# A change to a kernel

A Trainium2 kernel in raw Bass. Each change is traced through the code before it is run; then its result is given, and at the end why.

## The inputs

From the reference program:

~~~python
D_MODEL = 1024
BATCH = 1
SEQ = 1024
DEPTH = 2
CTX_LEN = 256
GRID_W = 64
HEAD_DIM = 64
ATTN_WIDTH = D_MODEL // 2
SGU_WIDTH = D_MODEL // 4
FOURIER_WIDTH = D_MODEL // 4
MIX_WIDTH = ATTN_WIDTH + SGU_WIDTH + FOURIER_WIDTH
N_Q_HEADS = ATTN_WIDTH // HEAD_DIM
N_KV_HEADS = N_Q_HEADS // 4
KV_WIDTH = N_KV_HEADS * HEAD_DIM
SGU_HEAD_DIM = 64
N_SGU_HEADS = SGU_WIDTH // SGU_HEAD_DIM
FOURIER_GROUP_DIM = 64
N_FOURIER_GROUPS = FOURIER_WIDTH // FOURIER_GROUP_DIM
IN_WIDTH = ATTN_WIDTH + 2 * KV_WIDTH + 2 * SGU_WIDTH + FOURIER_WIDTH
Q_END = ATTN_WIDTH
K_END = Q_END + KV_WIDTH
V_END = K_END + KV_WIDTH
U_END = V_END + SGU_WIDTH
G_END = U_END + SGU_WIDTH
WINDOW = 128
BLOCK = 128
CHUNK = 128
D_FF = 4 * D_MODEL
ROPE_THETA = 10000.0
EPS = 1e-6
NEG_INF = -1e30
DEPTH_2 = 1
ROPE_THETA_2 = 500000.0
NORM_EPS = 1e-6
NEG_BIG = -1e30
MLA_HEADS = 8
MLA_NOPE_DIM = 64
MLA_ROPE_DIM = 32
MLA_V_DIM = 64
MLA_Q_RANK = 384
MLA_KV_RANK = 256
Q_BLOCK = 128
DIL_HEADS = 8
def setup_inputs(seed=0):
    out = dict(first_inputs(seed))
    for name, value in second_inputs(seed + 1).items():
        if name != "x":
            out[name + "_2"] = value
    return out
def setup_inputs(seed=0):
    import zlib
    import numpy as np
    out = dict(_drawn_inputs(seed))
    spreads = {}
    factors = {'g_pre_mix': 2.87,
     'sink': 64.0,
     'b_sgu': 6.63,
     'g_sgu': 8.0,
     'g_mix': 2.857,
     'g_post_ff': 2.704,
     'b_ada_2': 4.94,
     'g_mix_2': 8.0,
     'g_q_2': 8.0,
     'w_uq_2': 4.547,
     'g_kv_2': 8.0,
     'g_ffn_2': 6.761,
     'b_router_2': 8.0}
    for name, (base, spread) in spreads.items():
        noise = np.random.default_rng([zlib.crc32(name.encode()), seed]).standard_normal(out[name].shape)
        drawn = base * np.exp(spread * noise) if base else spread * noise
        out[name] = __import__('jax').numpy.asarray(drawn.astype(out[name].dtype))
    for name, factor in factors.items():
        out[name] = (out[name] * factor).astype(out[name].dtype)
    return out
~~~

## The kernel

This version passes the check below. Parts that the changes do not touch are left out, as marked.

~~~python
from contextlib import ExitStack
import concourse.bass as bass
from concourse import mybir
F32 = mybir.dt.float32
I32 = mybir.dt.int32
ALU = mybir.AluOpType
ACT = mybir.ActivationFunctionType
AX_X = mybir.AxisListType.X
P = 128
D = 1024
KD = D // P
FF = 4096
EPS = 1e-6
BANK = 512
NEG = -1e30
RING = 4
SLOT = 4096
N_EXP = 16
CAP = 128
ROW_ADA, ROW_PRE, ROW_MIX, ROW_POST, ROW_FF, ROW_POSTFF, ROW_BSGU = 0, 48, 56, 64, 72, 80, 88
ROW_C, ROW_CCTX = 96, 104
ROW2_MIX, ROW2_Q, ROW2_KV, ROW2_FFN, ROW2_FINAL, ROW2_POS = 48, 56, 59, 61, 69, 96
Q0, K0, V0, U0, G0, F0 = 0, 512, 640, 768, 1024, 1280
class Signal:
    def __init__(self, sem):
        self.sem = sem
        self.planned = 0
    def span(self, n):
        base = self.planned
        self.planned += n
        return base
class Steps:
    def __init__(self, sem):
        self.sem = sem
        self.n = 0
        self.var = None
    def loop(self, var, per):
        self.var, self.per, self.start = var, per, self.n
# ... lines 39 to 42 left out
    def done(self, eng, ins):
        ins.then_inc(self.sem, 1)
        self.n += 1
        eng.wait_ge(self.sem, self.n if self.var is None else self.var * self.per + self.n)
class Ring:
    def __init__(self, slots, landed, used):
        self.slots, self.landed, self.used, self.n = slots, landed, used, 0
    def take(self, n):
        base = self.n
        self.n += n
        return base
    def load(self, sp, n, src, cols, more=0):
        s = n % RING
        if n >= RING:
            sp.wait_ge(self.used.sem, n - RING + 1 + more)
        dst = self.slots[:, s, 0:cols]
        if len(src.shape) == 3:
            dst = dst.rearrange("p (a b) -> p a b", a=src.shape[1])
        sp.dma_start(dst, src).then_inc(self.landed[s], 16)
    def ready(self, pe, n, trip=0, per=0):
        pe.wait_ge(self.landed[n % RING], 16 * (n // RING + 1) + trip * (16 * per // RING))
    def view(self, n, a):
        return self.slots[:, n % RING, :].rearrange("p (a b) -> p a b", a=a)
class Stage:
    def load(self, sp):
        pass
    def tensor(self, pe):
        pass
    def vector(self, dve):
        pass
# ... lines 73 to 76 left out
def build(nc, A, consts, out):
    ctx = ExitStack()
    with ctx:
        def sb(name, shape, dt=F32):
            return ctx.enter_context(nc.sbuf_tensor(name, shape, dt))
        def signal(name):
            return Signal(ctx.enter_context(nc.semaphore(name)))
        X = sb("X", [P, 8, D])
        WB = sb("WB", [P, RING, SLOT])
        AR = sb("AR", [P, 22528])
        IDENT = sb("IDENT", [P, P])
        ONES = sb("ONES", [P, P])
        EPSC = sb("EPSC", [P, 1])
# ... lines 90 to 95 stand in the diff
        DFTF = sb("DFTF", [P, 256])
        KCT = sb("KCT", [P, 2, 256])
        VC = sb("VC", [P, 2, P])
        WST = sb("WST", [P, 4, P])
        GSGU = sb("GSGU", [P, 256])
        SINK = sb("SINK", [P, 2, 8])
        STAT = sb("STAT", [P, 128])
        GATE = sb("GATE", [P, D])
        INV = sb("INV", [P, 24])
        IOTA_I = sb("IOTA_I", [P, P + 8], I32)
        IDX = sb("IDX", [P, N_EXP], I32)
        GT = sb("GT", [P, N_EXP])
        RF = ROPE[:, :, :].rearrange("p a b -> p (a b)")
        ROPE2 = RF[:, 0:768].rearrange("p (t a) -> p t a", t=8)
        KR = RF[:, 768:1024].rearrange("p (t a) -> p t a", t=8)
        PS = ctx.enter_context(nc.psum_tensor("PS", [P, 8, BANK], F32))
        def area(off, *shape):
            n = 1
            for s in shape:
                n *= s
            v = AR[:, off:off + n]
            if len(shape) == 2:
                return v.rearrange("p (a b) -> p a b", a=shape[0])
            if len(shape) == 3:
                return v.rearrange("p (a b c) -> p a b c", a=shape[0], b=shape[1])
            return v
# ... lines 122 to 133 left out
        freed_d = signal("psum_taken_by_dve")
# ... lines 135 to 144 left out
        block_used = signal("ring_block_used")
        landed = [ctx.enter_context(nc.semaphore(f"ring_slot{i}_landed")) for i in range(RING)]
        ring = Ring(WB, landed, block_used)
# ... lines 148 to 159 left out
        s_pv = signal("pe_values")
        s_out = signal("dve_heads_out")
        misc_dma = signal("misc_dma_landed")
        out_dma = signal("result_stored")
        s_diag = signal("dve_diagonals")
        s_gather = [signal(f"rows_gathered_{b}") for b in range(2)]
        s_scatter = signal("rows_scattered")
        s_xet = signal("pe_expert_rows_turned")
        s_gu = signal("pe_gate_up")
        s_act = signal("act_silu")
        s_hid = signal("dve_expert_hidden")
# ... lines 171 to 176 stand in the diff
        stage_end = {e: ctx.enter_context(nc.semaphore(f"{e}_stage_end")) for e in ("pe", "act", "dve", "pool")}
        x_spill = nc.dram_tensor("x_spill", (P, 8 * D), F32).ap()
        h2_dram = nc.dram_tensor("h2_rows", (1024, D), F32).ap()
        y_dram = nc.dram_tensor("y_rows", (1024, D), F32).ap()
        def dstep(dve, ins):
            steps_d.done(dve, ins)
        def astep(act, ins):
            steps_a.done(act, ins)
        def stat(a, b):
            return STAT[:, a:b]
        class Setup(Stage):
            def __init__(self):
                self.rows = area(0, 3, P)
                self.pos_i = sb("pos_i", [P, P], I32)
                self.mm = mm.span(1)
                self.nconst = 8
                self.sgu_raw = None
            def load(self, sp):
                sp.dma_start(IDENT[:, :], consts["ident"]).then_inc(consts_in.sem, 16)
                sp.dma_start(XC, A["ctx"][0].rearrange("(t p) d -> p t d", p=P)).then_inc(consts_in.sem, 16)
                sp.dma_start(ROPE[:, :, :], consts["rope"]).then_inc(consts_in.sem, 16)
                sp.dma_start(WMASK[:, :], consts["wmask"]).then_inc(consts_in.sem, 16)
                sp.dma_start(DFTF[:, :], consts["dftf"]).then_inc(consts_in.sem, 16)
                sp.dma_start(SINK[:, :, :], A["sink"].partition_broadcast(P)).then_inc(consts_in.sem, 16)
                sp.dma_start(INV[:, :], consts["inv"]).then_inc(consts_in.sem, 16)
                sp.dma_start(self.pos_i[ROW2_POS:ROW2_POS + 8, :],
                             A["positions_2"].rearrange("a (t p) -> (a t) p", p=P)).then_inc(consts_in.sem, 16)
            def pool(self, gp):
                nc.gpsimd.memset(ONES[:, :], 1.0).then_inc(ones_set.sem, 1)
# ... lines 206 to 226 left out
            def vector(self, dve):
                dve.wait_ge(consts_in.sem, 16 * self.nconst)
                dve.wait_ge(rows_zero.sem, 1)
                ins = nc.vector.tensor_copy(self.rows[ROW2_POS:ROW2_POS + 8, 2, :], self.pos_i[ROW2_POS:ROW2_POS + 8, :])
                dstep(dve, ins)
                dve.wait_ge(mm.sem, self.mm + 1)
                dstep(dve, nc.vector.tensor_copy(VEC[:, :, :], PS[:, 0, 0:384].rearrange("p (a b) -> p a b", a=3)))
# ... lines 234 to 245 left out
        class Modulate(Stage):
            TURNS = 7
            def __init__(self, l):
                self.l = l
                self.nv = 2 if l < 2 else 1
                self.w = A["w_ada"][l] if l < 2 else A["w_ada_2"][0]
                self.rows = area(0, 12, BANK)
                self.blocks = ring.take(12)
                self.mm = mm.span(13)
                self.fd = freed_d.span(12)
            def load(self, sp):
                for b in range(12):
                    ring.load(sp, self.blocks + b, self.w[:, 512 * b:512 * b + 512].rearrange("(k p) n -> p k n", p=P), SLOT)
                if self.l == 0:
                    sp.dma_start(X[:, :, :], A["x"][0].rearrange("(t p) d -> p t d", p=P)).then_inc(x_in.sem, 16)
# ... lines 261 to 263 left out
            def turn(self, pe, b):
                nv = self.nv
                pe.wait_ge(freed_d.sem, self.fd + b + 1)
# ... lines 267 to 271 left out
            def tensor(self, pe):
                nv = self.nv
                for b in range(12):
                    ring.ready(pe, self.blocks + b)
                    w = ring.view(self.blocks + b, 8)
                    if b >= 7:
                        pe.wait_ge(freed_d.sem, self.fd + b - 6)
                    for k in range(8):
                        lhs = SC[:, 0:2, k] if nv == 2 else SC[:, 2, k:k + 1]
                        last = nc.tensor.matmul(PS[0:nv, b % 7, :], lhs, w[:, k, :], start=(k == 0), stop=(k == 7))
                    last.then_inc(mm.sem, 1)
                    pe.wait_ge(mm.sem, self.mm + b + 1)
                    pe.sem_inc(block_used.sem, 1)
                    if b:
                        self.turn(pe, b - 1)
                self.turn(pe, 11).then_inc(mm.sem, 1)
            def vector(self, dve):
                nv = self.nv
# ... lines 290 to 308 stand in the diff
                self.K = width // P
                self.width = width
                self.H = max(1, T // 4)
                self.per = T // self.H
                self.G = self.H * self.K
                self.sq = squares.span(T)
                self.rt = roots.span(1)
                self.nm = normed.span(T)
                self.mm = mm.span(self.G)
                self.fa = freed_a.span((self.G + 1) // 2)
                self.fd = freed_d.span(self.G // 2)
            def scalar(self, act):
# ... lines 321 to 327 left out
                for g in range(0, self.G, 2):
# ... lines 329 to 331 left out
                    if self.shift is None:
                        ins = nc.scalar.activation(self.dst(c, h), PS[:, g % 8, 0:n], ACT.Copy, scale=self.scale[:, c:c + 1])
                    else:
                        ins = nc.scalar.activation(self.dst(c, h), PS[:, g % 8, 0:n], ACT.Identity, bias=self.shift[:, c:c + 1],
                                                   scale=self.scale[:, c:c + 1])
                    ins.then_inc(freed_a.sem, 1)
# ... lines 338 to 342 left out
            def vector(self, dve):
# ... lines 344 to 346 left out
                for t in range(T):
                    nc.vector.tensor_scalar(self.xn[:, t, :], self.x[:, t, 0:self.width], stat(16 + t, 17 + t), None,
                                            ALU.mult).then_inc(normed.sem, 1)
                for g in range(1, self.G, 2):
# ... lines 351 to 353 left out
                    if self.shift is not None:
                        ins = nc.vector.tensor_scalar(self.dst(c, h), PS[:, g % 8, 0:n], self.scale[:, c:c + 1],
                                                      self.shift[:, c:c + 1], ALU.mult, ALU.add)
                    else:
                        ins = nc.vector.tensor_scalar(self.dst(c, h), PS[:, g % 8, 0:n], self.scale[:, c:c + 1],
                                                      None, ALU.mult)
                    ins.then_inc(freed_d.sem, 1)
            def tensor(self, pe):
                for g in range(self.G):
                    h, c = g // self.K, g % self.K
                    pe.wait_ge(normed.sem, self.nm + self.per * (h + 1))
# ... lines 365 to 371 left out
        class Product(Stage):
            def __init__(self, blocks, groups, K):
# ... lines 374 to 382 left out
            def load(self, sp):
                for b, (src, cols) in enumerate(self.src):
                    ring.load(sp, self.base + b, src, cols)
            def nth(self, g):
                return sum(1 for x in self.groups[:g + 1] if x[3] == self.groups[g][3])
            def tensor(self, pe):
                seen = -1
                for g, (b, ops, n, who, take) in enumerate(self.groups):
# ... lines 391 to 402 left out
                    if g + 1 == len(self.groups) or self.groups[g + 1][0] != b:
                        pe.drain().then_inc(block_used.sem, 1)
            def vector(self, dve):
                for g, (b, ops, n, who, take) in enumerate(self.groups):
                    if who == "dve":
                        dve.wait_ge(mm.sem, self.mm + g + 1)
                        take(nc.vector, PS[:, g % 8, 0:n]).then_inc(freed_d.sem, 1)
            def scalar(self, act):
                for g, (b, ops, n, who, take) in enumerate(self.groups):
                    if who == "act":
                        act.wait_ge(mm.sem, self.mm + g + 1)
                        take(nc.scalar, PS[:, g % 8, 0:n]).then_inc(freed_a.sem, 1)
        def to(dst):
            def take(eng, bank):
                if eng is nc.vector:
                    return nc.vector.tensor_copy(dst, bank)
                return nc.scalar.activation(dst, bank, ACT.Copy)
            return take
        def to_gelu(dst):
            def take(eng, bank):
                return nc.scalar.activation(dst, bank, ACT.Gelu_apprx_tanh)
# ... lines 424 to 447 left out
        def rotate(dve, x, cos, sin, heads, parts, half, t1, t2):
# ... lines 449 to 452 left out
            for r in range(parts):
                for f in range(2):
                    lo, sw = (2 * r + f) * half, (2 * r + 1 - f) * half
                    s = sin[:, lo:lo + half].unsqueeze(1).broadcast_to([P, heads, half])
                    ins = nc.vector.tensor_tensor(b[:, :, lo:lo + half], x[:, :, sw:sw + half], s, ALU.mult)
            dstep(dve, ins)
            dstep(dve, nc.vector.tensor_tensor(x, a, b, ALU.add))
        class TurnKeys(Stage):
            def __init__(self, px, T, kt, c0, keep_v):
                self.px, self.T, self.kt, self.c0, self.keep_v = px, T, kt, c0, keep_v
                self.H = max(1, T // 4)
                self.per = T // self.H
                self.mm = mm.span(self.H)
# ... lines 466 to 481 left out
        class Mixers(Stage):
            def __init__(self, l, px, ft, T):
# ... lines 484 to 497 left out
            def load(self, sp):
                for b in range(self.nb):
                    src = consts["dfts"][b] if self.T == 8 else consts["dftc"]
                    ring.load(sp, self.blocks + b, src, 512 * self.T)
# ... lines 502 to 579 left out
        class Attention(Stage):
# ... lines 581 to 727 left out
            def vector(self, dve):
                nden = (1 if self.local or self.masked else 0) + (1 if self.ctx_keys else 0) + (1 if self.sink is not None else 0)
                with dve.Fori(0, self.trips) as i:
# ... lines 731 to 734 left out
                    else:
                        n, w = self.turns()
                        dve.wait_ge(s_turned.sem, self.c[s_turned] + i + 1)
                        cols = n * self.T * P
# ... lines 739 to 842 left out
        class MergeNorm(Stage):
            def __init__(self, px, T):
                self.px, self.T = px, T
                self.parts = ((0, 512), (U0, G0), (G0, F0))
                self.sq = squares.span(3)
                self.rt = roots.span(2)
                self.junk = area(0, T, D)
            def scalar(self, act):
                T = self.T
                for p_, (a, b) in enumerate(self.parts):
                    o = (0, 512, 768)[p_]
                    for t in range(T):
                        ins = nc.scalar.activation(self.junk[:, t, o:o + b - a], self.px[:, t, a:b], ACT.Square,
# ... lines 856 to 859 left out
                for p_ in (1, 2):
                    ins = nc.scalar.activation(stat(32 + 8 * p_, 32 + 8 * p_ + T), stat(8 * p_, 8 * p_ + T), ACT.Sqrt, bias=EPSC[:, :],
                                               scale=1.0 / 256)
                ins.then_inc(roots.sem, 1)
            def vector(self, dve):
                T = self.T
                dve.wait_ge(roots.sem, self.rt + 2)
                for p_ in range(3):
                    ins = nc.vector.reciprocal(stat(64 + 8 * p_, 64 + 8 * p_ + T), stat(32 + 8 * p_, 32 + 8 * p_ + T))
# ... lines 869 to 873 left out
        class Turn(Stage):
            def __init__(self, T, src, dst, gain):
                self.T, self.src, self.dst, self.gain = T, src, dst, gain
                self.H = max(1, T // 4)
                self.per = T // self.H
                self.G = self.H * KD
                self.mm = mm.span(self.G)
                self.fa = freed_a.span(self.G // 2)
                self.fd = freed_d.span(self.G // 2)
# ... lines 883 to 891 left out
            def scalar(self, act):
                n = self.per * P
                for g in range(0, self.G, 2):
                    h, c = g // KD, g % KD
                    act.wait_ge(mm.sem, self.mm + g + 1)
                    nc.scalar.activation(self.dst(c, n * h, n * h + n), PS[:, g % 8, 0:n], ACT.Copy,
                                         scale=self.gain[:, c:c + 1] if self.gain is not None else 1.0).then_inc(freed_a.sem, 1)
            def vector(self, dve):
                n = self.per * P
                for g in range(1, self.G, 2):
                    h, c = g // KD, g % KD
                    dve.wait_ge(mm.sem, self.mm + g + 1)
                    if self.gain is not None:
                        ins = nc.vector.tensor_scalar(self.dst(c, n * h, n * h + n), PS[:, g % 8, 0:n], self.gain[:, c:c + 1], None, ALU.mult)
                    else:
                        ins = nc.vector.tensor_copy(self.dst(c, n * h, n * h + n), PS[:, g % 8, 0:n])
                    ins.then_inc(freed_d.sem, 1)
        class Spread(Stage):
            def __init__(self, col, dst, scratch, copy_to=None):
                self.col, self.dst, self.dg = col, dst, scratch
                self.mm = mm.span(1)
                self.sd = s_diag.span(1)
            def vector(self, dve):
                for c in range(8):
                    ins = nc.vector.tensor_scalar(self.dg[:, P * c:P * c + P], IDENT[:, :], self.col[:, c:c + 1], None, ALU.mult)
                ins.then_inc(s_diag.sem, 1)
                dve.wait_ge(mm.sem, self.mm + 1)
                nc.vector.tensor_copy(self.dst.rearrange("p (a b) -> p a b", b=BANK), PS[:, 0:2, :])
# ... lines 920 to 924 left out
        class OutProduct(Stage):
            def __init__(self, w, mt, x, T, rms, scratch):
                self.w, self.mt, self.x, self.T, self.rms = w, mt, x, T, rms
                self.blocks = ring.take(2)
                self.mm = mm.span(T)
                self.sq = squares.span(T if rms else 0)
                self.rt = roots.span(T if rms else 0)
                self.fd = freed_d.span(T)
                self.tmp = scratch
                self.junk = scratch[:, 2048:3072]
            def load(self, sp):
                for b in range(2):
                    ring.load(sp, self.blocks + b, rows_of(self.w, 512 * b, 512 * b + 512), SLOT)
            def banks(self, t):
                return PS[:, 2 * (t % 4):2 * (t % 4) + 2, :]
            def tensor(self, pe):
                for b in range(2):
                    ring.ready(pe, self.blocks + b)
                for t in range(self.T):
                    if t >= 4:
                        pe.wait_ge(freed_d.sem, self.fd + t - 3)
# ... lines 946 to 950 left out
                pe.drain().then_inc(block_used.sem, 2)
            def scalar(self, act):
                if not self.rms:
                    return
                for t in range(self.T):
# ... lines 956 to 959 left out
                    nc.scalar.activation(stat(8 + t, 9 + t), stat(t, t + 1), ACT.Sqrt, bias=EPSC[:, :], scale=1.0 / D).then_inc(roots.sem, 1)
            def vector(self, dve):
                gate = GATE[:, :].rearrange("p (a b) -> p a b", b=BANK)
                for t in range(self.T):
                    tmp = self.tmp[:, 1024 * (t % 2):1024 * (t % 2) + 1024]
                    tv = tmp.rearrange("p (a b) -> p a b", b=BANK)
                    if self.rms:
                        dve.wait_ge(roots.sem, self.rt + t + 1)
                        dstep(dve, nc.vector.reciprocal(stat(16 + t, 17 + t), stat(8 + t, 9 + t)))
                        ins = nc.vector.scalar_tensor_tensor(tv, self.banks(t), stat(16 + t, 17 + t), gate, ALU.mult, ALU.mult)
                    else:
                        dve.wait_ge(mm.sem, self.mm + t + 1)
                        ins = nc.vector.tensor_tensor(tv, self.banks(t), gate, ALU.mult)
                    ins.then_inc(freed_d.sem, 1)
# ... lines 974 to 999 stand in the diff
            def tensor(self, pe):
# ... lines 1001 to 1014 stand in the diff
                                    last = nc.tensor.matmul(PS[:, g % 8, 0:self.N], w1[:, k, P * x:P * x + P],
                                                            HT[:, k, self.N * y:self.N * y + self.N], start=(k == 0), stop=(k == KD - 1))
                                last.then_inc(mm.sem, 1)
                                if m == 4 * H - 1:
                                    pe.drain().then_inc(block_used.sem, 1)
                            else:
                                h = x * P // self.N
                                if y == 0 and (x * P) % self.N == 0:
                                    pe.wait_ge(hid_done.sem, self.hd + i * 8 * H + b * 4 * H + 4 * (h + 1))
                                for k in range(4):
# ... lines 1025 to 1036 stand in the diff
                            g = b * G + m
                            dve.wait_ge(mm.sem, self.mm + i * 2 * G + g + 1)
                            if kind == "hid":
                                nc.vector.tensor_scalar(self.hid[:, x, self.N * y:self.N * y + self.N], PS[:, g % 8, 0:self.N], 0.0, None,
                                                        ALU.max).then_inc(freed_d.sem, 1)
                            else:
                                a = self.acc[:, x, 512 * y:512 * y + 512]
# ... lines 1044 to 1049 stand in the diff
                    for b in range(2):
                        for m, (kind, x, y) in enumerate(self.groups()):
                            if kind == "hid":
                                act.wait_ge(freed_d.sem, self.fd + i * 2 * G + b * G + m + 1)
                                v = self.hid[:, x, self.N * y:self.N * y + self.N]
                                nc.scalar.activation(v, v, ACT.Square).then_inc(hid_done.sem, 1)
        class AddNormed(Stage):
            def __init__(self, x, T, acc, junk):
                self.x, self.T, self.acc, self.junk = x, T, acc, junk
                self.sq = squares.span(T)
                self.rt = roots.span(1)
            def scalar(self, act):
                T = self.T
                for t in range(T):
                    nc.scalar.activation(self.junk[:, t, :], self.acc[:, t, :], ACT.Square, accum_out=stat(t, t + 1)).then_inc(squares.sem, 1)
                act.wait_ge(squares.sem, self.sq + T)
                nc.scalar.activation(stat(8, 8 + T), stat(0, T), ACT.Sqrt, bias=EPSC[:, :], scale=1.0 / D).then_inc(roots.sem, 1)
            def vector(self, dve):
                T = self.T
                dve.wait_ge(roots.sem, self.rt + 1)
                dstep(dve, nc.vector.reciprocal(stat(16, 16 + T), stat(8, 8 + T)))
                for t in range(T):
                    a = self.acc[:, t, :]
                    dstep(dve, nc.vector.scalar_tensor_tensor(a, a, stat(16 + t, 17 + t), GATE[:, :], ALU.mult, ALU.mult))
                    nc.vector.tensor_tensor(self.x[:, t, :], self.x[:, t, :], a, ALU.add)
        def layer_stream(l, s, x, T):
            px = area(8192, T, 1280)
            ft = area(18432, 2, 1024) if T == 8 else area(16384, 2, 256)
            xn = area(8192, T, D)
            kt = area(0, 2, 1024) if T == 8 else KCT
            st = [Norm(x, T, DER[:, s, 0, :], MODC[:, s, 0:8], HT, xn),
                  input_projection(l, T, px, ft)]
            st += [Mixers(l, px, ft, T), TurnKeys(px, T, kt, K0, T == 2),
                   layer_attention(l, px, ft, T, T == 8), MergeNorm(px, T)]
            def mixed(t, c):
                a = P * c if c < 4 else U0 + P * (c - 4)
                return px[:, t, a:a + P]
            st += [Turn(T, mixed, lambda c, a, b: HT[:, c, a:b], VEC[:, l, ROW_MIX:ROW_MIX + 8]),
                   Spread(DER[:, s, 2, :], GATE[:, :], area(8192, 1024)),
# ... lines 1089 to 1095 stand in the diff
            px = area(8192, 2, 256)
            groups = [(0, (lambda n, k, t=t: (HT[:, k, P * t:P * t + P], WB[:, n % RING, 0:2048].rearrange("p (k n) -> p k n", k=8)[:, k, :])),
                       256, "dve", to(px[:, t, :])) for t in range(2)]
            return [Norm(XC, 2, DER[:, 1, 0, :], MODC[:, 1, 0:8], HT, area(10240, 2, D)),
                    Product([(rows_of(A["w_in"][l], K0, U0), 2048)], groups, KD),
                    TurnKeys(px, 2, KCT, 0, True)]
        class Rotations(Stage):
            def __init__(self):
                self.d = misc_dma.span(16)
                self.rt = roots.span(1)
# ... lines 1106 to 1108 left out
            def vector(self, dve):
# ... lines 1110 to 1113 left out
                for quarter, r in ((0, area(576, 8, 24)), (1, area(768, 8, 24))):
# ... lines 1115 to 1121 left out
                    ins = nc.vector.tensor_scalar(r, r, -3.1415925, None, ALU.max)
                    dstep(dve, ins)
                ins = nc.vector.tensor_copy(stat(0, 1), stat(0, 1))
                ins.then_inc(roots.sem, 1)
# ... lines 1126 to 1132 left out
        class RotateHeads(Stage):
            def __init__(self, xs, at, w, heads, table, keep=None):
                self.xs, self.at, self.w, self.heads, self.table, self.keep = xs, at, w, heads, table, keep
            def vector(self, dve):
                w = self.w
                for t in range(8):
                    cos = ROPE2[:, t, self.table:self.table + w].unsqueeze(1).broadcast_to([P, self.heads, w])
                    sin = ROPE2[:, t, self.table + w:self.table + 2 * w]
                    for x in self.xs:
                        rotate(dve, x[:, t, :, self.at:self.at + w], cos, sin, self.heads, 1, w // 2, xarea(7000, 512), xarea(7600, 512))
        class LoadTable(Stage):
            def __init__(self, dst, src):
                self.dst, self.src = dst, src
                self.d = misc_dma.span(16)
# ... lines 1147 to 1149 left out
        class Copy(Stage):
            def __init__(self, dst, src):
                self.dst, self.src = dst, src
            def vector(self, dve):
                nc.vector.tensor_copy(self.dst, self.src)
        class Rows(Stage):
            def __init__(self, xn, scale, shift, zero):
                self.xn, self.scale, self.shift, self.zero = xn, scale, shift, zero
                self.nm = normed.span(8)
                self.d = out_dma.span(16)
                self.z = zeroed.span(1)
                self.s = s_scatter.span(48)
            def vector(self, dve):
                for t in range(8):
                    x = self.xn[:, t, :]
                    dstep(dve, nc.vector.tensor_tensor(x, x, self.scale, ALU.mult))
                    nc.vector.tensor_tensor(x, x, self.shift, ALU.add).then_inc(normed.sem, 1)
# ... lines 1167 to 1170 left out
            def pool(self, gp):
                nc.gpsimd.memset(self.zero, 0.0).then_inc(zeroed.sem, 1)
                gp.wait_ge(zeroed.sem, self.z + 1)
                gp.dma_start(y_dram.rearrange("(t p) d -> p t d", p=P),
                             self.zero.unsqueeze(1).broadcast_to([P, 8, D])).then_inc(s_scatter.sem, 48)
                gp.wait_ge(s_scatter.sem, self.s + 48)
        class Route(Stage):
            def __init__(self, off):
# ... lines 1179 to 1199 left out
            def pool(self, gp):
                with nc.allow_non_contiguous_dma(reason="16 columns of the router"):
                    gp.dma_start(self.wr, A["w_router_2"][0].rearrange("(k p) e -> p k e", p=P)).then_inc(misc_dma.sem, 16)
# ... lines 1203 to 1232 left out
            def vector(self, dve):
# ... lines 1234 to 1264 left out
                with dve.Fori(0, N_EXP // 2) as i:
                    for b in range(2):
                        dve.wait_ge(s_turned.sem, self.used + 2 * i + b - 1)
                        for t in range(8):
                            ins = nc.vector.tensor_scalar(self.hot[b][:, t, :], self.iota, self.pos[:, bass.ds(i * 2 + b, 1), t], None,
# ... lines 1270 to 1275 left out
        class Experts(Stage):
            def __init__(self):
# ... lines 1278 to 1289 left out
            def load(self, sp):
                with sp.Fori(0, N_EXP // 2) as i:
                    for b in range(2):
                        for j, (name, h) in enumerate((("w_gate_2", 0), ("w_up_2", 0), ("w_gate_2", 1), ("w_up_2", 1),
                                                       ("w_down_2", 0), ("w_down_2", 1))):
                            w = A[name][0].rearrange("e k n -> (e k) n")
                            src = w[bass.ds(i * 2048 + 1024 * b, 1024), 512 * h:512 * h + 512].rearrange("(k p) n -> p k n", p=P)
                            ring.load(sp, self.blocks + 6 * b + j, src, SLOT, more=12 * i)
            def trips(self, eng, body):
# ... lines 1299 to 1394 left out
            def vector(self, dve):
                dve.sem_inc(s_ye.sem, 1)
                dve.wait_ge(s_xet.sem, self.b[s_xet] + 1)
                nc.vector.tensor_copy(self.xet[0][:, 4:8, :], self.half(1)).then_inc(s_ptd.sem, 1)
                self.trips(dve, self.expert_dve)
# ... lines 1400 to 1415 left out
        class Finish(Stage):
            def __init__(self, y, gf):
                self.y, self.gf = y, gf
                self.d = misc_dma.span(16)
                self.sq = squares.span(8)
                self.rt = roots.span(1)
                self.nm = normed.span(16)
                self.o = out_dma.span(128)
# ... lines 1424 to 1426 left out
            def vector(self, dve):
                dve.wait_ge(misc_dma.sem, self.d + 16)
                for t in range(8):
                    dstep(dve, nc.vector.tensor_tensor(self.y[:, t, :], self.y[:, t, :], GATE[:, :], ALU.mult))
                    nc.vector.tensor_tensor(X[:, t, :], X[:, t, :], self.y[:, t, :], ALU.add).then_inc(normed.sem, 1)
                dve.wait_ge(roots.sem, self.rt + 1)
                dstep(dve, nc.vector.reciprocal(stat(16, 24), stat(8, 16)))
                for t in range(8):
                    nc.vector.scalar_tensor_tensor(X[:, t, :], X[:, t, :], stat(16 + t, 17 + t), self.gf, ALU.mult, ALU.mult).then_inc(normed.sem, 1)
            def scalar(self, act):
                for t in range(8):
                    act.wait_ge(normed.sem, self.nm + t + 1)
                    nc.scalar.activation(self.y[:, t, :], X[:, t, :], ACT.Square, accum_out=stat(t, t + 1)).then_inc(squares.sem, 1)
                act.wait_ge(squares.sem, self.sq + 8)
                nc.scalar.activation(stat(8, 16), stat(0, 8), ACT.Sqrt, bias=EPSC[:, :], scale=1.0 / D).then_inc(roots.sem, 1)
                for t in range(8):
                    act.wait_ge(normed.sem, self.nm + 8 + t + 1)
                    act.dma_start(out[0, P * t:P * t + P, :], X[:, t, :]).then_inc(out_dma.sem, 16)
                act.wait_ge(out_dma.sem, self.o + 128)
        def second_block():
# ... lines 1447 to 1500 left out
            def stage_m(i):
                nc.vector.tensor_copy(sq2, q[:, :, bass.ts(i, 192)])
                for h in range(2):
                    nc.vector.tensor_copy(sk2[:, :, 96 * h:96 * h + 64], kv[:, :, bass.ds(i * 256 + 128 * h, 64)])
                    ins = nc.vector.tensor_copy(sk2[:, :, 96 * h + 64:96 * h + 96], KR)
# ... lines 1506 to 1517 left out
            st += [Turn(8, mixed, lambda c, a, b: mt[:, c, a:b], None),
                   LoadTable(XF, x_spill),
                   Spread(MODC[:, 0, 16:24], GATE[:, :], area(0, 1024)),
                   OutProduct(A["w_out_2"][0], mt, X, 8, False, area(0, 4096)),
                   Norm(X, 8, DER[:, 0, 1, :], MODC[:, 0, 24:32], HT, area(8192, 8, D)),
                   Spread(DER[:, 0, 1, :], area(20480, 1024), area(16384, 1024)),
                   Spread(MODC[:, 0, 24:32], area(21504, 1024), area(16384, 1024)),
                   Rows(area(8192, 8, D), area(20480, 1024), area(21504, 1024), area(16384, 1024)),
                   Route(8192),
                   Experts(),
                   Spread(MODC[:, 0, 40:48], GATE[:, :], area(0, 1024)),
                   Spread(VEC[:, 2, ROW2_FINAL:ROW2_FINAL + 8], area(2048, 1024), area(0, 1024)),
# ... lines 1530 to 1537 stand in the diff
            fence_no[me] += 1
            for other in stage_end:
                if other != me:
                    eng.wait_ge(stage_end[other], fence_no[me])
        block = ctx.enter_context(nc.Block())
        @block.sync
        def _(sp):
            for st in stages:
                st.load(sp)
        @block.tensor
# ... lines 1548 to 1566 left out
def shape_tables():
# ... lines 1568 to 1572 left out
    col = np.tile(np.arange(64), 16).astype(np.float32)
# ... lines 1574 to 1622 left out
~~~

## The check

Each version is built for the chip and then run in the instruction-level simulator with its race detector on. The run must end, and the outputs must be finite and agree with the reference within bounds. A version can fail by a data race, a semaphore race, a deadlock, NaN or inf, wrong values, a read of memory that it has not written, or a refusal by the build. The simulator fills memory that was never written with NaN and refuses most reads of bytes that still belong to an earlier tile.

## Change 1, to the kernel above

~~~diff
--- before.py
+++ after.py
@@ -90,6 +90,7 @@
         VEC = sb("VEC", [P, 3, P])
         SC = sb("SC", [P, 3, 8])
         MODC = sb("MODC", [P, 2, 48])
+        MODN = sb("MODN", [P, 2, 48])
         DER = sb("DER", [P, 2, 4, 8])
         ROPE = sb("ROPE", [P, 2, 512])
         WMASK = sb("WMASK", [P, 384])
@@ -171,6 +172,9 @@
         s_ye = signal("dve_expert_out")
         normed_lg = signal("dve_logits_shifted")
         normed_aff = signal("dve_affinities")
+        mod_sums = signal("dve_ada_sums")
+        mod_columns = signal("pe_ada_columns")
+        mod_kept = signal("dve_ada_columns_kept")
         steps_d = Steps(ctx.enter_context(nc.semaphore("dve_steps")))
         steps_a = Steps(ctx.enter_context(nc.semaphore("act_steps")))
         steps_g = Steps(ctx.enter_context(nc.semaphore("pool_steps")))
@@ -290,19 +294,23 @@
                 for b in range(12):
                     dve.wait_ge(mm.sem, self.mm + b + 1)
                     nc.vector.tensor_copy(self.rows[0:nv, b, :], PS[0:nv, b % 7, :]).then_inc(freed_d.sem, 1)
-                l = self.l
                 dve.wait_ge(mm.sem, self.mm + 13)
-                raw = PS[:, self.TURNS, 0:96].rearrange("p (j s) -> p j s", s=2)
-                g1, g2 = (ROW_PRE, ROW_FF) if l < 2 else (ROW2_MIX, ROW2_FFN)
-                for s in range(self.nv):
-                    dstep(dve, nc.vector.tensor_tensor(MODC[:, s, :], raw[:, :, s], VEC[:, l, 0:48], ALU.add))
-                    nc.vector.scalar_tensor_tensor(DER[:, s, 0, :], MODC[:, s, 8:16], 1.0, VEC[:, l, g1:g1 + 8],
-                                                   ALU.add, ALU.mult)
-                    nc.vector.scalar_tensor_tensor(DER[:, s, 1, :], MODC[:, s, 32:40], 1.0, VEC[:, l, g2:g2 + 8],
-                                                   ALU.add, ALU.mult)
-                    if l < 2:
-                        nc.vector.tensor_tensor(DER[:, s, 2, :], MODC[:, s, 16:24], VEC[:, l, ROW_POST:ROW_POST + 8], ALU.mult)
-                        nc.vector.tensor_tensor(DER[:, s, 3, :], MODC[:, s, 40:48], VEC[:, l, ROW_POSTFF:ROW_POSTFF + 8], ALU.mult)
+                raw = PS[:, self.TURNS, 0:96].rearrange("p (j s) -> p s j", s=2)
+                gains(dve, self.l, self.nv, raw)
+        class Gains(Stage):
+            def __init__(self, l):
+                self.l = l
+            def vector(self, dve):
+                gains(dve, self.l, 2 if self.l < 2 else 1, MODN)
+        def gains(dve, l, nv, raw):
+            g1, g2 = (ROW_PRE, ROW_FF) if l < 2 else (ROW2_MIX, ROW2_FFN)
+            for s in range(nv):
+                dstep(dve, nc.vector.tensor_tensor(MODC[:, s, :], raw[:, s, :], VEC[:, l, 0:48], ALU.add))
+                nc.vector.scalar_tensor_tensor(DER[:, s, 0, :], MODC[:, s, 8:16], 1.0, VEC[:, l, g1:g1 + 8], ALU.add, ALU.mult)
+                nc.vector.scalar_tensor_tensor(DER[:, s, 1, :], MODC[:, s, 32:40], 1.0, VEC[:, l, g2:g2 + 8], ALU.add, ALU.mult)
+                if l < 2:
+                    nc.vector.tensor_tensor(DER[:, s, 2, :], MODC[:, s, 16:24], VEC[:, l, ROW_POST:ROW_POST + 8], ALU.mult)
+                    nc.vector.tensor_tensor(DER[:, s, 3, :], MODC[:, s, 40:48], VEC[:, l, ROW_POSTFF:ROW_POSTFF + 8], ALU.mult)
         class Norm(Stage):
             def __init__(self, x, T, scale, shift, ht, xn, width=D, share=None):
                 self.x, self.T, self.scale, self.shift, self.ht, self.xn = x, T, scale, shift, ht, xn
@@ -974,26 +982,46 @@
                     dve.wait_ge(freed_d.sem, self.fd + t + 1)
                     nc.vector.tensor_tensor(self.x[:, t, :], self.x[:, t, :], tmp, ALU.add)
         class Mlp(Stage):
-            def __init__(self, l, T, acc, hid):
-                self.l, self.T, self.acc, self.hid = l, T, acc, hid
+            def __init__(self, l, T, acc, hid, coming=None):
+                self.l, self.T, self.acc, self.hid, self.coming = l, T, acc, hid, coming
                 self.H = max(1, T // 4)
                 self.N = P * T // self.H
                 self.G = 4 * self.H + 2 * T
                 assert self.G % 8 == 0
                 self.trips = FF // 1024
-                self.blocks = ring.take(4 * self.trips)
+                self.per = 4 if coming is None else 8
+                self.blocks = ring.take(self.per * self.trips)
                 self.mm = mm.span(2 * self.G * self.trips)
                 assert freed_d.planned >= 8
                 self.fd = freed_d.span(2 * self.G * self.trips)
                 self.hd = hid_done.span(8 * self.H * self.trips)
                 self.z = zeroed.span(1)
+                if coming is not None:
+                    self.cond = (0, 1) if coming < 2 else (2,)
+                    self.wada = A["w_ada"][coming] if coming < 2 else A["w_ada_2"][0]
+                    self.nops = 16 * len(self.cond)
+                    self.sums = mod_sums.span(2 * self.nops * self.trips)
+                    self.cols = mod_columns.span(2 * self.trips + 1)
+                    self.kept = mod_kept.span(2 * self.trips + 1)
             def load(self, sp):
                 w1, w2 = A["w_ff1"][self.l], A["w_ff2"][self.l]
                 with sp.Fori(0, self.trips) as i:
                     for b in range(2):
                         c = i * 1024 + 512 * b
-                        ring.load(sp, self.blocks + 2 * b, w1[:, bass.ds(c, 512)].rearrange("(k p) n -> p k n", p=P), SLOT, more=4 * i)
-                        ring.load(sp, self.blocks + 2 * b + 1, w2[bass.ds(c, 512), :].rearrange("(k p) n -> p k n", p=P), SLOT, more=4 * i)
+                        n = self.block(b)
+                        more = self.per * i
+                        ring.load(sp, n, w1[:, bass.ds(c, 512)].rearrange("(k p) n -> p k n", p=P), SLOT, more=more)
+                        ring.load(sp, n + 1, w2[bass.ds(c, 512), :].rearrange("(k p) n -> p k n", p=P), SLOT, more=more)
+                        if self.coming is not None:
+                            for a in range(2):
+                                src = self.wada[:, bass.ds(i * 1536 + 768 * b + 384 * a, 384)]
+                                ring.load(sp, n + 2 + a, src.rearrange("(k p) n -> p k n", p=P), 3072, more=more)
+            def block(self, b):
+                return self.blocks + self.per // 2 * b
+            def ada(self, b, a):
+                slot = WB[:, (self.block(b) + 2 + a) % RING, :]
+                return slot[:, 0:3072].rearrange("p (k n) -> p k n", k=8), slot[:, 3072:3072 + 384 * len(self.cond)].rearrange(
+                    "p (s n) -> p s n", n=384)
             def groups(self):
                 g = [("hid", c, h) for h in range(self.H) for c in range(4)]
                 return g + [("out", t, n) for t in range(self.T) for n in range(2)]
@@ -1001,14 +1029,16 @@
                 G, H = self.G, self.H
                 with pe.Fori(0, self.trips) as i:
                     for b in range(2):
-                        n1 = self.blocks + 2 * b
+                        n1 = self.block(b)
                         w1, w2 = ring.view(n1, 8), ring.view(n1 + 1, 4)
                         for m, (kind, x, y) in enumerate(self.groups()):
                             g = b * G + m
                             if m == 0:
-                                ring.ready(pe, n1, i, 4)
+                                ring.ready(pe, n1, i, self.per)
+                                if self.coming is not None:
+                                    pe.wait_ge(mod_kept.sem, self.kept + 2 * i + b + 1)
                             if m == 4 * H:
-                                ring.ready(pe, n1 + 1, i, 4)
+                                ring.ready(pe, n1 + 1, i, self.per)
                             pe.wait_ge(freed_d.sem, self.fd + i * 2 * G + g - 7)
                             if kind == "hid":
                                 for k in range(KD):
@@ -1025,12 +1055,47 @@
                                     last = nc.tensor.matmul(PS[:, g % 8, :], self.hid[:, k, P * x:P * x + P],
                                                             w2[:, k, 512 * y:512 * y + 512], start=(k == 0), stop=(k == 3))
                                 last.then_inc(mm.sem, 1)
-                        pe.drain().then_inc(block_used.sem, 1)
+                        if self.coming is None:
+                            pe.drain().then_inc(block_used.sem, 1)
+                        else:
+                            pe.wait_ge(mod_sums.sem, self.sums + i * 2 * self.nops + (b + 1) * self.nops)
+                            pe.wait_ge(freed_d.sem, self.fd + i * 2 * G + (b + 1) * G - 7)
+                            for a in range(2):
+                                sums = self.ada(b, a)[1]
+                                for si in range(len(self.cond)):
+                                    for j in range(3):
+                                        c = 6 * si + 3 * a + j
+                                        last = nc.tensor.matmul(PS[:, 0, c:c + 1], sums[:, si, P * j:P * j + P], ONES[:, 0:1],
+                                                                start=True, stop=True)
+                            last.then_inc(mod_columns.sem, 1)
+                            pe.drain().then_inc(block_used.sem, 3)
+            def add_rows(self, dve, i, b, o):
+                nv = len(self.cond)
+                a, k, si = o // (8 * nv), o // nv % 8, o % nv
+                w, sums = self.ada(b, a)
+                col = SC[:, self.cond[si], k:k + 1]
+                if k == 0:
+                    if si == 0:
+                        ring.ready(dve, self.block(b) + 2 + a, i, self.per)
+                        dve.wait_ge(mod_columns.sem, self.cols + 2 * i + b + 1)
+                    ins = nc.vector.tensor_scalar(sums[:, si, :], w[:, k, :], col, None, ALU.mult)
+                else:
+                    dve.wait_ge(mod_sums.sem, self.sums + i * 2 * self.nops + b * self.nops + o - nv + 1)
+                    ins = nc.vector.scalar_tensor_tensor(sums[:, si, :], w[:, k, :], col, sums[:, si, :], ALU.mult, ALU.add)
+                ins.then_inc(mod_sums.sem, 1)
+            def keep_columns(self, dve, i, b):
+                dve.wait_ge(mod_columns.sem, self.cols + 2 * i + b + 2)
+                n = 6 * len(self.cond)
+                nc.vector.tensor_copy(MODN[:, 0:len(self.cond), bass.ds(i * 12 + 6 * b, 6)],
+                                      PS[:, 0, 0:n].rearrange("p (s j) -> p s j", j=6)).then_inc(mod_kept.sem, 1)
             def pool(self, gp):
                 nc.gpsimd.memset(self.acc, 0.0).then_inc(zeroed.sem, 1)
             def vector(self, dve):
                 G, H = self.G, self.H
                 dve.wait_ge(zeroed.sem, self.z + 1)
+                if self.coming is not None:
+                    dve.sem_inc(mod_columns.sem, 1)
+                    dve.sem_inc(mod_kept.sem, 1)
                 with dve.Fori(0, self.trips) as i:
                     for b in range(2):
                         for m, (kind, x, y) in enumerate(self.groups()):
@@ -1044,6 +1109,11 @@
                                 if x == 0 and y == 0:
                                     dve.wait_ge(freed_d.sem, self.fd + i * 2 * G + g - 4 * H)
                                 nc.vector.tensor_tensor(a, a, PS[:, g % 8, :], ALU.add).then_inc(freed_d.sem, 1)
+                            if self.coming is not None:
+                                for o in range(m * self.nops // G, (m + 1) * self.nops // G):
+                                    self.add_rows(dve, i, b, o)
+                        if self.coming is not None:
+                            self.keep_columns(dve, i, b)
             def scalar(self, act):
                 G, H = self.G, self.H
                 with act.Fori(0, self.trips) as i:
@@ -1089,7 +1159,7 @@
                    OutProduct(A["w_out"][l], HT, x, T, True, area(8192, 4096)),
                    Norm(x, T, DER[:, s, 1, :], MODC[:, s, 24:32], HT, xn),
                    Spread(DER[:, s, 3, :], GATE[:, :], area(8192, 1024)),
-                   Mlp(l, T, area(8192, T, D), area(16384, 4, P * T)),
+                   Mlp(l, T, area(8192, T, D), area(16384, 4, P * T), l + 1 if T == 8 else None),
                    AddNormed(x, T, area(8192, T, D), area(0, T, D))]
             return st
         def context_kv(l):
@@ -1530,8 +1600,8 @@
                    Finish(area(8192, 8, D), area(2048, 1024))]
             return st
         stages = [Setup(), Modulate(0)] + layer_stream(0, 1, XC, 2) + layer_stream(0, 0, X, 8)
-        stages += [Modulate(1)] + context_kv(1) + layer_stream(1, 0, X, 8)
-        stages += [Modulate(2)] + second_block()
+        stages += [Gains(1)] + context_kv(1) + layer_stream(1, 0, X, 8)
+        stages += [Gains(2)] + second_block()
         fence_no = {e: 0 for e in stage_end}
         def fence(eng, me):
             eng.drain().then_inc(stage_end[me], 1)
~~~

### Trace

1. Diff, in order.
- `MODN` [P,2,48] fp32 is added to SBUF.
- Signals `mod_sums`, `mod_columns`, `mod_kept` are added.
- `Modulate.vector` now calls `gains(...)` with a `p s j` view of bank 7. A `Gains` stage calls it with `MODN`.
- `Mlp.__init__` takes `coming`, and the ring takes 8 blocks a trip instead of 4.
- `load` adds two 3072-column ada blocks per half trip.
- `tensor` adds a `mod_kept` wait, column matmuls into bank 0, and a drain worth 3.
- `add_rows`, `keep_columns` and two `sem_inc` lines go on DVE.
- `layer_stream` passes `l + 1` when T is 8. `Modulate(1)` and `Modulate(2)` become `Gains`.

2. Space. `MODN` costs 384 bytes per partition. The printed tensors sum as follows: X, WB and AR 188416; IDENT, ONES, EPSC 1028; VEC to WMASK 7904; DFTF to GT 12608; `pos_i` 512. That is 210468, and 210852 with `MODN`. The Trainium skill's SBUF page leaves about 208 KiB, so about 2,000 bytes remain. HT and XC are declared among the left-out lines; AR's unclaimed ranges (0 to 8192, 20480 to 22528) fit them as views. It closes on the printed sum.

3. Slot layout. `slot[:, 0:3072]` holds 8×384 weights, and the sums start at 3072. With two conditions the end is 3072+768 = 3840, below SLOT 4096. With one it is 3456. No overlap with the next slot.

4. Ring counts. Per half trip the blocks are w1, w2, a0, a1, which is exactly RING, so slots repeat every half. PE increments `block_used` by 1 at m = 7 (H = 2), then by 3 at the end: 4 a half, 8 a trip, and `more = 8*i` agrees. The next w1 waits for one more use and gets it from the m = 7 drain; the next w2, a0, a1 need counts reached only by the +3. `ready` adds 16*8/4 = 32 per trip, two loads per slot. After four trips 32 blocks are both taken and used. With `coming=None`, `per` is 4 and the old arithmetic returns.

5. Does DVE write sums over a block still being read? The first write for each `a` is at k = 0, si = 0, behind `ring.ready(dve, ...)`. That load was issued only after SP saw the slot's previous block used, so earlier PE reads are finished. For previous sums there is also the `mod_columns` wait: (0,0) needs cols+1, supplied by `sem_inc`; (0,1) needs cols+2, after PE's first columns; (3,1) needs cols+8, after seven PE increments. All ordered.

6. The sum chain. `o` splits into a, k, si; with nv = 2, a = o//16, k = o//2%8. For o = 2 the wait is base+1, which op 0 gives; for o = 31 it is base+30, op 29 complete. The op read back is always o−nv, same si. The Trainium skill's VectorE page warns that DRAIN does not make a same-engine read-after-write safe; this wait supplies the ordering. With nv = 1, nops = 16 and the wait is base+o. The loop `m*nops//G` with G = 24 covers 0..31 or 0..15 exactly, ending at nops.

7. Bank 0 at the end of a half. PE waits `freed_d` at (b+1)G−7. Bank 0's last group is (b+1)G−8, index 16 for b = 0, whose release makes the count 17 = 24−7. So the bank is evacuated. DVE's accumulations that this wait does not count read banks 1..7, which differ. PE writes 12 columns and increments on the last; the PSUM page's warning about `first_mm` clearing a whole bank concerns open accumulations, and each column matmul here is start and stop in one.

8. Could the next half's m = 0 group overwrite columns before they are copied? PE waits `mod_kept` at kept+2i+b+1: (0,0) needs 1, from `sem_inc`; (0,1) needs 2, after `keep_columns(0,0)`; (1,0) needs 3. The copy waits cols+2i+b+2, which is 2 at (0,0) and 9 at (3,1). DVE's read is fenced on both sides.

9. Deadlock. DVE's adds at m = 0 need a0 landed. SP issues a0 once the preceding half's uses arrive, and those need nothing from the current half. PE's end of half needs all sums, all issued by DVE by m = 23. PE's out groups need only DVE's evacuations, up to seven groups behind. Then columns, then copy, then the next half. No circle.

10. Semaphore ownership. `mod_columns` is raised by DVE once and by PE eight times, total 9 = span 2*4+1. Can a PE increment meet DVE's first wait? PE's first comes only after all nops sums, which follow that wait. `mod_kept` also totals 9. For the second `Mlp`, stage fences separate the initial increments from the previous tail. `mod_sums` spans 256 and then 128, matching the ops.

11. Values. Weight columns start at 1536i+768b+384a+128j, which is column index 12i+6b+3a+j. PSUM column 6si+3a+j, copied as (s, j) into `bass.ds(i*12 + 6*b, 6)`, lands there. Trip 3, b = 1 fills 42..47. The matmul gives sums transposed times ones: the sum over partitions with column index on the output partition, as `VEC` bias columns require. Conditions are (0,1) for layer 1 and (2,) for the second block, as in `Modulate`, whose `SC[:, 2, k:k+1]` served nv = 1.

12. Operands and first writers. `scalar_tensor_tensor` takes w, a [P,1] scalar and sums, all SBUF from partition 0: legal on VectorE and clear of its quadrant hazard. Matmul operands are SBUF and the output PSUM. k = 0 writes sums before they are read. `Gains(1)` reads both `MODN` rows, written for (0,1); `Gains(2)` reads only row 0, written for (2,). The copies are fenced by the stage drain, and `dstep` orders MODC before DER.

13. What goes with `Modulate(1)` and `(2)`: their ring takes and signal spans, counted at construction, so absolute counts stay consistent. The X load was only under `l == 0`. `MODC` and `DER` are rewritten after the Mlp's stage fence, so no reader of layer 0's values remains. `gains` is a local defined before any emission.

14. Weighing. No failing path appears. The riskiest new access is the column matmul into bank 0 between two halves. It closes by `freed_d` at (b+1)G−7 before it and the `mod_kept` wait after it. Residual risk sits in left-out lines and the builder's handling of looped waits. The version is expected to pass.

Verdict before the run: it passes the check (chance of passing: 87 in 100).

### Result

The version passed the check.

## Why change 1 passed

A near version deadlocked:

~~~text
DeadlockException: Deadlock detected!
simulate(): machine quiescent with 6 timeline(s) still parked — deadlock:
  Core 0: DVE waits for PE, PE waits for DVE.
  The program has branches, so an instruction said to be still to come may never run.
  Core 0: DVE is stuck at I-18064 (FusedRegOps, just before kernel.py:1089): pe_ada_columns (Sem145) is 1 and must be >= 2. PE I-3113 (Matmult, kernel.py:1068) would add 1, but comes 12 instructions after I-3100, where PE is stuck; 4 more instructions would add to it.
[cut]
~~~

From that version to this one:

~~~diff
--- before.py
+++ after.py
@@ -1110,6 +1110,7 @@
                                     dve.wait_ge(freed_d.sem, self.fd + i * 2 * G + g - 4 * H)
                                 nc.vector.tensor_tensor(a, a, PS[:, g % 8, :], ALU.add).then_inc(freed_d.sem, 1)
-                            if self.coming is not None and m < self.nops:
-                                self.add_rows(dve, i, b, m)
+                            if self.coming is not None:
+                                for o in range(m * self.nops // G, (m + 1) * self.nops // G):
+                                    self.add_rows(dve, i, b, o)
                         if self.coming is not None:
                             self.keep_columns(dve, i, b)
~~~

The most fragile place is the agreement between how many sums DVE issues in a half trip and how many PE waits for. PE waits on `self.sums + i * 2 * self.nops + (b + 1) * self.nops`. For the first such stage `self.cond` is `(0, 1)`, so nops is 32, while a half has only G = 24 groups. The line `range(m * self.nops // G, (m + 1) * self.nops // G)` yields exactly 0 to 31 over m = 0 to 23, and 0 to 15 when nops is 16.

The near version issued one operation per group under `m < self.nops`, so 24 of 32. PE would then wait for 32 while `mod_sums` stayed at 24, and DVE would wait in `keep_columns(0, 0)` for `mod_columns` at 2. The message shows that DVE wait: `pe_ada_columns` is 1 and must reach 2, and PE's column matmul would add 1 but lies behind I-3100. The message does not name PE's wait; it is likely the `mod_sums` one.

The rule comes from the code: every increment a wait counts must be issued before that wait can pass. Bank 0 reuse is kept right by the `freed_d` and `mod_kept` waits.

The trace in hindsight. The forecast was right. Step 6 decided it: it ran the distribution of operations and found 0..31 or 0..15, the count PE waits for; the near version breaks exactly that.

Step 9 is false in "PE's out groups need only DVE's evacuations, up to seven groups behind". Out groups also wait on `hid_done`, raised by ACT, and on w2 having landed. The count g − 7 means group g − 8 is released, eight behind. No cycle follows, because ACT's squares depend only on earlier DVE releases.

Step 2 guessed that HT and XC are views of AR, and it is false in calling 0 to 8192 and 20480 to 22528 unclaimed: printed lines use both, for example `kt = area(0, 2, 1024)` and the `Spread` into `area(20480, 1024)`. Steps 10 and 13 rested on left-out lines for the per-stage fence. The pass settles space and ordering for this version in the simulator, not on the chip.

To carry over. When one engine's work is spread over another loop's iterations and a second engine waits for a fixed total, check that the spreading issues exactly that total for every shape, especially when operations outnumber iterations.
